# Moving the gate weight load into the projection phase, and rerouting the decode attention output through a token-major DRAM scratch into the mixer

A Trainium2 kernel in raw Bass, reviewed for correctness before it was run.

## The reference

~~~python
import math
import jax, jax.numpy as jnp
from jax import lax
import numpy as np
D_MODEL = 1024
BATCH = 1
SEQ = 1024
DEPTH = 1
DEC_BATCH = 8
DEC_SEQ = 8
PAST_LEN = 4096
PAGE_SIZE = 128
GLA_HEADS = 4
GLA_DV = D_MODEL // (2 * GLA_HEADS)
GLA_DK = GLA_DV // 2
GLA_GATE_RANK = 16
GLA_GATE_NORMALIZER = 16.0
GLA_CHUNK = 64
DIFF_HEADS = 4
DIFF_DV = D_MODEL // (2 * DIFF_HEADS)
DIFF_DH = DIFF_DV // 2
ROPE_THETA = 10000.0
Q_BLOCK = 128
_FF_RAW = -(-8 * D_MODEL // 3)
D_FF = -(-_FF_RAW // 256) * 256
PLE_DIM = 256
EPS = 1e-6
GLA_WIDTH = GLA_HEADS * GLA_DV
DIFF_WIDTH = DIFF_HEADS * DIFF_DV
MIX_WIDTH = GLA_WIDTH + DIFF_WIDTH
IN_SIZES = (GLA_HEADS * GLA_DK, GLA_HEADS * GLA_DK, GLA_WIDTH, GLA_WIDTH, GLA_GATE_RANK,
            DIFF_HEADS * 2 * DIFF_DH, DIFF_HEADS * 2 * DIFF_DH, DIFF_WIDTH)
IN_WIDTH = sum(IN_SIZES)
kernel_name = 'hybrid_gla_diffattn_step'
F32 = jnp.float32
def rmsnorm(x, g):
    xf = x.astype(F32)
    y = xf * lax.rsqrt(jnp.mean(xf * xf, axis=-1, keepdims=True) + EPS)
    return (y * g.astype(F32)).astype(x.dtype)
def rope(x, pos):
    half = x.shape[-1] // 2
    inv = ROPE_THETA ** (-jnp.arange(half, dtype=F32) / half)
    ang = pos.astype(F32)[:, None] * inv[None, :]
    cos = jnp.cos(ang)[:, None, None, :]
    sin = jnp.sin(ang)[:, None, None, :]
    xf = x.astype(F32)
    x1, x2 = xf[..., :half], xf[..., half:]
    return jnp.concatenate([x1 * cos - x2 * sin, x2 * cos + x1 * sin], axis=-1).astype(x.dtype)
def lambda_init_fn(layer_idx):
    return 0.8 - 0.6 * math.exp(-0.3 * layer_idx)
def diff_lambda(lam_params, lam_init):
    lp = lam_params.astype(F32)
    return jnp.exp(jnp.sum(lp[0] * lp[1])) - jnp.exp(jnp.sum(lp[2] * lp[3])) + lam_init
def mixer_inputs(xn, pos, w_in, w_gk2, b_gk, q_norm_g, k_norm_g):
    B, T, _ = xn.shape
    proj = xn @ w_in
    splits = [int(s) for s in np.cumsum(IN_SIZES)[:-1]]
    gq, gk, gv, gg, glr, dq, dk, dv = jnp.split(proj, splits, axis=-1)
    gq = gq.reshape(B, T, GLA_HEADS, GLA_DK) * (GLA_DK ** -0.5)
    gk = gk.reshape(B, T, GLA_HEADS, GLA_DK)
    gv = gv.reshape(B, T, GLA_HEADS, GLA_DV)
    log_a = jax.nn.log_sigmoid((glr @ w_gk2 + b_gk).astype(F32)) / GLA_GATE_NORMALIZER
    log_a = log_a.reshape(B, T, GLA_HEADS, GLA_DK)
    dq = rope(rmsnorm(dq.reshape(B, T, DIFF_HEADS, 2, DIFF_DH), q_norm_g), pos)
    dk = rope(rmsnorm(dk.reshape(B, T, DIFF_HEADS, 2, DIFF_DH), k_norm_g), pos)
    dv = dv.reshape(B, T, DIFF_HEADS, DIFF_DV)
    return (gq, gk, gv, log_a, gg), (dq, dk, dv)
def gla_chunked(q, k, v, log_a, s0):
    B, T, H, DK = q.shape
    DV = v.shape[-1]
    C = min(GLA_CHUNK, T)
    n = -(-T // C)
    pad = n * C - T
    def blocks(a):
        a = jnp.pad(a, ((0, 0), (0, pad), (0, 0), (0, 0)))
        return a.reshape(B, n, C, H, a.shape[-1]).transpose(1, 0, 3, 2, 4)
    causal = jnp.tril(jnp.ones((C, C), dtype=bool))[:, :, None]
    def step(S, blk):
        qb, kb, vb, ab = blk
        qf, kf, vf = qb.astype(F32), kb.astype(F32), vb.astype(F32)
        b = jnp.cumsum(ab.astype(F32), axis=2)
        rel = jnp.where(causal, b[:, :, :, None, :] - b[:, :, None, :, :], -jnp.inf)
        A = jnp.sum(qf[:, :, :, None, :] * kf[:, :, None, :, :] * jnp.exp(rel), axis=-1)
        o = (jnp.einsum('bhts,bhsv->bhtv', A, vf)
             + jnp.einsum('bhtk,bhkv->bhtv', qf * jnp.exp(b), S))
        b_last = b[:, :, -1:, :]
        S = (jnp.exp(b_last[:, :, 0, :])[..., None] * S
             + jnp.einsum('bhsk,bhsv->bhkv', kf * jnp.exp(b_last - b), vf))
        return S, o
    S, o = lax.scan(step, s0.astype(F32), tuple(blocks(a) for a in (q, k, v, log_a)))
    o = o.transpose(1, 0, 3, 2, 4).reshape(B, n * C, H, DV)[:, :T]
    return o.astype(v.dtype), S.astype(s0.dtype)
def diff_attend_prompt(q, k, v, lam):
    B, S, H, _, DH = q.shape
    nb = S // Q_BLOCK
    qb = q.reshape(B, nb, Q_BLOCK, H, 2, DH).transpose(1, 0, 2, 3, 4, 5)
    kpos = jnp.arange(S)
    scale = DH ** -0.5
    def blk(args):
        i, qi = args
        s = jnp.einsum('bqhcd,bkhcd->bhcqk', qi, k).astype(F32) * scale
        qpos = i * Q_BLOCK + jnp.arange(Q_BLOCK)
        s = jnp.where(kpos[None, :] <= qpos[:, None], s, -jnp.inf)
        a = jax.nn.softmax(s, axis=-1)
        w = a[:, :, 0] - lam * a[:, :, 1]
        return jnp.einsum('bhqk,bkhv->bqhv', w.astype(v.dtype), v)
    o = lax.map(blk, (jnp.arange(nb), qb))
    return o.transpose(1, 0, 2, 3, 4).reshape(B, S, H, v.shape[-1])
def diff_attend_sample(q, k, v, lam, k_past, v_past):
    T = q.shape[1]
    P = k_past.shape[1]
    scale = q.shape[-1] ** -0.5
    s_past = jnp.einsum('bqhcd,bkhcd->bhcqk', q, k_past).astype(F32) * scale
    s_new = jnp.einsum('bqhcd,bkhcd->bhcqk', q, k).astype(F32) * scale
    s_new = jnp.where(jnp.tril(jnp.ones((T, T), dtype=bool)), s_new, -jnp.inf)
    a = jax.nn.softmax(jnp.concatenate([s_past, s_new], axis=-1), axis=-1)
    w = (a[:, :, 0] - lam * a[:, :, 1]).astype(v.dtype)
    return (jnp.einsum('bhqk,bkhv->bqhv', w[..., :P], v_past)
            + jnp.einsum('bhqk,bkhv->bqhv', w[..., P:], v))
def mixer_output(gla_o, gla_g, diff_o, lam_init, w_out, gla_norm_g, diff_norm_g):
    B, T = gla_o.shape[:2]
    go = rmsnorm(gla_o, gla_norm_g).reshape(B, T, GLA_WIDTH) * jax.nn.silu(gla_g)
    do = (rmsnorm(diff_o, diff_norm_g) * (1.0 - lam_init)).reshape(B, T, DIFF_WIDTH)
    return jnp.concatenate([go, do], axis=-1) @ w_out
def trunk_layer(x, p, pos, gla_s0, attend, lam_init, attn_norm_g, w_in, w_gk2, b_gk,
                q_norm_g, k_norm_g, lam_params, gla_norm_g, diff_norm_g, w_out,
                ffn_norm_g, w_ffn_gate, w_ffn_up, w_ffn_down, ple_norm_g, w_ple_gate, w_ple_proj):
    xn = rmsnorm(x, attn_norm_g)
    (gq, gk, gv, log_a, gg), (dq, dk, dv) = mixer_inputs(xn, pos, w_in, w_gk2, b_gk,
                                                        q_norm_g, k_norm_g)
    gla_o, gla_s = gla_chunked(gq, gk, gv, log_a, gla_s0)
    lam = diff_lambda(lam_params, lam_init)
    diff_o = attend(dq, dk, dv, lam)
    h = x + mixer_output(gla_o, gg, diff_o, lam_init, w_out, gla_norm_g, diff_norm_g)
    hn = rmsnorm(h, ffn_norm_g)
    h = h + (jax.nn.silu(hn @ w_ffn_gate) * (hn @ w_ffn_up)) @ w_ffn_down
    gate = jax.nn.sigmoid(rmsnorm(h, ple_norm_g) @ w_ple_gate)
    h = h + gate * (p @ w_ple_proj)
    return h, dk, dv, gla_s
def setup_inputs(seed: int = 0) -> dict:
    key = jax.random.key(seed)
    ks = iter(jax.random.split(key, 40))
    n_pages = PAST_LEN // PAGE_SIZE
    n_pool = (DEC_BATCH * n_pages * 5) // 4
    def nrm(shape, scale):
        return jax.random.normal(next(ks), shape, F32) * scale
    def gain(shape):
        return 1.0 + 0.05 * jax.random.normal(next(ks), shape, F32)
    perm = jax.random.permutation(next(ks), n_pool)
    page_table = perm[:DEC_BATCH * n_pages].reshape(DEC_BATCH, n_pages).astype(jnp.int32)
    return {
        'x_prompt': nrm((BATCH, SEQ, D_MODEL), 1.0),
        'x_sample': nrm((DEC_BATCH, DEC_SEQ, D_MODEL), 1.0),
        'p_prompt': nrm((DEPTH, BATCH, SEQ, PLE_DIM), 1.0),
        'p_sample': nrm((DEPTH, DEC_BATCH, DEC_SEQ, PLE_DIM), 1.0),
        'cache_k': nrm((DEPTH, n_pool, PAGE_SIZE, DIFF_HEADS, 2, DIFF_DH), 1.0),
        'cache_v': nrm((DEPTH, n_pool, PAGE_SIZE, DIFF_HEADS, DIFF_DV), 1.0),
        'state_gla': nrm((DEPTH, DEC_BATCH, GLA_HEADS, GLA_DK, GLA_DV), 1.0),
        'page_table': page_table,
        'attn_norm_g': gain((DEPTH, D_MODEL)),
        'w_in': nrm((DEPTH, D_MODEL, IN_WIDTH), D_MODEL ** -0.5),
        'w_gk2': nrm((DEPTH, GLA_GATE_RANK, GLA_HEADS * GLA_DK), GLA_GATE_RANK ** -0.5),
        'b_gk': nrm((DEPTH, GLA_HEADS * GLA_DK), 0.1),
        'q_norm_g': gain((DEPTH, DIFF_DH)),
        'k_norm_g': gain((DEPTH, DIFF_DH)),
        'lam_params': nrm((DEPTH, 4, DIFF_DH), 0.1),
        'gla_norm_g': gain((DEPTH, GLA_DV)),
        'diff_norm_g': gain((DEPTH, DIFF_DV)),
        'w_out': nrm((DEPTH, MIX_WIDTH, D_MODEL), MIX_WIDTH ** -0.5),
        'ffn_norm_g': gain((DEPTH, D_MODEL)),
        'w_ffn_gate': nrm((DEPTH, D_MODEL, D_FF), D_MODEL ** -0.5),
        'w_ffn_up': nrm((DEPTH, D_MODEL, D_FF), D_MODEL ** -0.5),
        'w_ffn_down': nrm((DEPTH, D_FF, D_MODEL), D_FF ** -0.5),
        'ple_norm_g': gain((DEPTH, D_MODEL)),
        'w_ple_gate': nrm((DEPTH, D_MODEL, D_MODEL), D_MODEL ** -0.5),
        'w_ple_proj': nrm((DEPTH, PLE_DIM, D_MODEL), PLE_DIM ** -0.5),
    }
def reference(x_prompt, x_sample, p_prompt, p_sample, cache_k, cache_v, state_gla, page_table,
              attn_norm_g, w_in, w_gk2, b_gk, q_norm_g, k_norm_g, lam_params, gla_norm_g,
              diff_norm_g, w_out, ffn_norm_g, w_ffn_gate, w_ffn_up, w_ffn_down, ple_norm_g,
              w_ple_gate, w_ple_proj):
    B, S, _ = x_prompt.shape
    DB, T, _ = x_sample.shape
    n_pages = page_table.shape[1]
    past_len = n_pages * PAGE_SIZE
    pos_prompt = jnp.arange(S)
    pos_sample = past_len + jnp.arange(T)
    hp, hs = x_prompt, x_sample
    kp_l, vp_l, gp_l, ks_l, vs_l, gs_l = [], [], [], [], [], []
    for i in range(DEPTH):
        lam_init = lambda_init_fn(i)
        weights = (attn_norm_g[i], w_in[i], w_gk2[i], b_gk[i], q_norm_g[i], k_norm_g[i],
                   lam_params[i], gla_norm_g[i], diff_norm_g[i], w_out[i], ffn_norm_g[i],
                   w_ffn_gate[i], w_ffn_up[i], w_ffn_down[i], ple_norm_g[i], w_ple_gate[i],
                   w_ple_proj[i])
        s0 = jnp.zeros((B, GLA_HEADS, GLA_DK, GLA_DV), x_prompt.dtype)
        hp, k_new_p, v_new_p, g_new_p = trunk_layer(hp, p_prompt[i], pos_prompt, s0,
                                                     diff_attend_prompt, lam_init, *weights)
        k_past = cache_k[i, page_table].reshape(DB, past_len, DIFF_HEADS, 2, DIFF_DH)
        v_past = cache_v[i, page_table].reshape(DB, past_len, DIFF_HEADS, DIFF_DV)
        def attend_sample(q, k, v, lam, k_past=k_past, v_past=v_past):
            return diff_attend_sample(q, k, v, lam, k_past, v_past)
        hs, k_new_s, v_new_s, g_new_s = trunk_layer(hs, p_sample[i], pos_sample, state_gla[i],
                                                    attend_sample, lam_init, *weights)
        kp_l.append(k_new_p); vp_l.append(v_new_p); gp_l.append(g_new_p)
        ks_l.append(k_new_s); vs_l.append(v_new_s); gs_l.append(g_new_s)
    new_k_prompt = jnp.stack(kp_l)
    new_v_prompt = jnp.stack(vp_l)
    new_gla_prompt = jnp.stack(gp_l)
    new_k_sample = jnp.stack(ks_l)
    new_v_sample = jnp.stack(vs_l)
    new_gla_sample = jnp.stack(gs_l)
    return (hp, hs, new_k_prompt, new_v_prompt, new_gla_prompt, new_k_sample, new_v_sample, new_gla_sample)
_drawn_inputs = setup_inputs
def setup_inputs(seed=0):
    import zlib
    import numpy as np
    out = dict(_drawn_inputs(seed))
    spreads = {}
    factors = {'gla_norm_g': 3.152, 'ple_norm_g': 24.559, 'q_norm_g': 3.163, 'diff_norm_g': 3.203}
    for name, (base, spread) in spreads.items():
        noise = np.random.default_rng([zlib.crc32(name.encode()), seed]).standard_normal(out[name].shape)
        drawn = base * np.exp(spread * noise) if base else spread * noise
        out[name] = __import__('jax').numpy.asarray(drawn.astype(out[name].dtype))
    for name, factor in factors.items():
        out[name] = (out[name] * factor).astype(out[name].dtype)
    return out
~~~

## The kernel before

This version passed the check below.

Parts that the change does not touch are left out, as marked.

~~~python
import math
from contextlib import ExitStack
import numpy as np
import concourse.bass as bass
from concourse import mybir
F32 = mybir.dt.float32
F32R = mybir.dt.float32r
I32 = mybir.dt.int32
ALU = mybir.AluOpType
ACT = mybir.ActivationFunctionType
AX = mybir.AxisListType
P = 128
D = 1024
NP = 1024
DB, DS = 8, 8
NS = DB * DS
SPAN = 364
T = 3 * SPAN
KT = D // P
H = 4
DK = 64
DV = 128
FF = 2816
PLE = 256
PAST, PAGE = 4096, 128
NPG = PAST // PAGE
POOL = DB * NPG * 5 // 4
EPS = 1e-6
CHUNKS = [(0, 512), (512, 512), (NP, NS)]
TT = NP // P + 1
LAM_INIT = 0.8 - 0.6 * math.exp(0.0)
NEG = -1e30
C_GQ, C_GK, C_GV, C_GG, C_LR = 0, 256, 512, 1024, 1536
C_DQ, C_DK, C_DV = 1552, 2064, 2576
W_IN = 3088
CONST_COLS = {}
# ... lines 37 to 41 left out
N_CONST = _at
GAIN_COLS = {}
# ... lines 44 to 47 left out
N_GAIN = _at
# ... lines 49 to 57 left out
TB = 4 * T
BASE = 16512
O_CONST = BASE
O_RAW = O_CONST + 6144
O_HL = O_RAW + 2 * 4096
O_RB = O_HL + 3 * 8192
O_XH = O_RB + 2 * TB
O_XL = O_XH + KT * TB
O_U = O_XL + KT * TB
END = 229368
def make_memory(nc):
# ... lines 69 to 71 left out
    m.gains, o = m.at("gains", o, [P, N_GAIN])
    m.small, o = m.at("small", o, [P, 256])
    m.eps, o = m.at("eps", o, [P, 1])
    assert o <= O_RAW, o
# ... lines 76 to 79 left out
    m.xlo, _ = m.at("x_lo", O_XL, [P, KT, T], F32R)
    m.x_in, _ = m.at("x_in", O_U, [P, TT, D])
    m.g, o = m.at("gla_in", O_U, [P, 9, T])
    m.cos, o = m.at("cos", O_U + 7 * TB + 16, [P, T])
    m.sin, o = m.at("sin", o, [P, T])
    m.f, o = m.at("feat", o, [P, 2, T])
# ... lines 86 to 115 left out
def input_projection(nc, io, m, ps, scr, sems):
# ... lines 117 to 126 left out
    w_scaled = sems("p1_w_scaled")
    w_hi = sems("p1_w_hi")
    w_lo = sems("p1_w_lo")
    product_done = sems("p1_product_done")
    evacuated = sems("p1_evacuated")
    filled = sems("p1_filled")
    taken = sems("p1_taken")
    squared = sems("p1_squared")
    ln_done = sems("p1_ln_done")
    rs_done = sems("p1_rs_done")
    normed = sems("p1_normed")
    trig_in = sems("p1_trig_in")
    cos_done = sems("p1_cos_done")
    sin_done = sems("p1_sin_done")
    roped = sems("p1_roped")
    swapped = [sems(f"p1_swapped{u}") for u in range(2)]
    stored = [sems(f"p1_stored{u}") for u in range(2)]
    qk_stored = [sems(f"p1_qk_stored{u}") for u in range(2)]
    ident = const(m, "ident")
    dense, misc = ps["dense"], ps["misc"]
    x_banks = [misc[0], misc[1], ps["all"][:, 2, :], ps["all"][:, 5, :]]
    ssx = m.small[:, 0:16]
    lnx = m.small[:, 16:32]
    rsx = m.small[:, 32:48]
    groups = [(0, 4), (4, 8), (8, 9)]
    thirds = [(0, 3), (3, 6), (6, 9)]
    NT = 25
    XT = 3 * KT
# ... lines 155 to 172 left out
    with nc.Block() as block:
        @block.sync
        def _(sp):
# ... lines 176 to 182 left out
            def v_dst(t):
                new, smp = (io["new_v_prompt"], io["new_v_sample"]) if t < 4 else (scr["gv_p"], scr["gv_s"])
                c = t % 4 * DV
                return new.rearrange("(j p) c -> p j c", p=P)[:, :, c:c + DV], smp[:, c:c + DV]
# ... lines 187 to 195 left out
                    sp.dma_start(m.gains[:, :], io["gains"]).then_inc(gains_in, 16)
            sp.dma_start(m.x_in[0:NS, 8, :], io["x_sample"].rearrange("b s d -> (b s) d")).then_inc(x_ins[4], 16)
            load(0, 0, col_of(0))
            load(1, 1, col_of(1))
            for s in range(0, 20):
                u = s % 2
                sp.wait_ge(w_lo, s + 1)
                load(s + 2, u, col_of(s + 2))
                if s == 4:
                    sp.wait_ge(filled, XT)
                    sp.dma_start(m.cos[:, :], io["cos"]).then_inc(trig_in, 16)
                    sp.dma_start(m.sin[:, :], io["sin"]).then_inc(trig_in, 16)
                if 0 <= s - 2 < 8:
                    store_v(u, XT + 3 * (s - 2) + 3, *v_dst(s - 2))
                t = s - 2
                if 8 <= t < 16:
                    sp.wait_ge(normed, t - 7)
                    for a in range(4):
                        b = a ^ 1
                        sp.dma_start(m.xs[32 * a:32 * a + 32, u, :], m.xn[32 * b:32 * b + 32, u, :]
                                     ).then_inc(swapped[u], 16)
                t = s - 3
                if 8 <= t < 16:
                    sp.wait_ge(roped, t - 7)
                    sp.dma_start(scr["kT"][t - 8] if t < 12 else scr["qT"][t - 12], m.rot[:, t % 2, :]
                                 ).then_inc(qk_stored[t % 2], 16)
                t = s - 4
# ... lines 223 to 461 left out
                if 8 <= t < 16:
                    v = t % 2
                    dve.wait_ge(rs_done, t - 7)
                    dve.scalar_tensor_tensor(m.xn[:, v], m.f[:, v], gain(m, "k" if t < 12 else "q"), m.rs[:, v],
                                             ALU.mult, ALU.mult).then_inc(normed, 1)
                lo(s + 2, s % 2)
            with dve.Fori(0, 2) as i:
                lo(2 * i + 20, 0)
                lo(2 * i + 21, 1)
            lo(24, 0)
def gla_memory(m):
    o = O_RB
    m.gk2, o = m.at("gk2", o, [16, 2 * P])
    m.gv, o = m.at("gla_v", o, [P, TT - 1, H * DV])
    m.gvs, o = m.at("gla_v_sample", o, [NS, H * DV])
    m.b, o = m.at("gla_cum", o, [P, 2, T])
    m.keep, o = m.at("gla_keep", o, [P, T])
    m.t1, o = m.at("gla_t1", o, [P, 2, T])
    m.t2, o = m.at("gla_t2", o, [P, 2, T])
    m.dq, o = m.at("gla_dq", o, [P, 2, NP + NS])
    m.og, o = m.at("gla_o", o, [P, TT, H * DV])
    assert o <= O_U, o
    o = O_U + 9 * TB + 32
    m.eq, o = m.at("gla_eq", o, [P, 2, 2, NP + NS])
    m.e5, o = m.at("gla_e5", o, [P, 2, 2, 5, P])
# ... lines 487 to 504 left out
def gla(nc, io, m, ps, scr, sems):
    CH, SUB = P, 32
    NC = NP // CH
    NSUB = CH // SUB
    q_of, k_of, gate_of, low = 0, 2, 4, 8
    SC = DK ** -0.5
    names = ("loaded v_loaded s_loaded z_done sp_abs sp_min sp_exp sp_ln la_done keep_set cum_done dq_done eq_done "
             "dec_done zeroed e_ready k_ready q0_ready q1_ready scores kd_turned masked kd_copied o_done state_done s_updated "
             "o_copied es_in es_exp sk_ready s_scores s_masked s_kd s_o s_vblk s_state s_scaled s_added "
# ... lines 514 to 517 left out
    kd_bank = dense[0][:, 0, 0:2 * P].rearrange("p (r c) -> p r c", r=2)
    def o_bank(u):
        return dense[u][:, 1, :]
    def st_bank(u):
        return dense[u][:, 2, :]
    def squares(n):
        if n == 0:
            return m.eq[:].rearrange("p a k t -> p (a k t)")[:, 0:(TT - 1) * H * DV]
        return m.e5[0:NS].rearrange("p a b c d -> p (a b c d)")[:, 0:H * DV]
    with nc.Block() as block:
        @block.sync
        def _(sp):
            sp.dma_start(m.gk2[:, :], io["w_gk2"][0]).then_inc(s["loaded"], 16)
            sp.dma_start(m.gv[:, :, :], scr["gv_p"].rearrange("(c p) f -> p c f", p=P)).then_inc(s["v_loaded"], 16)
            sp.dma_start(m.gvs[:, :], scr["gv_s"]).then_inc(s["v_loaded"], 16)
            for pr in range(2):
                sp.dma_start(m.s0[:, pr], io["state_gla"][0, :, 2 * pr:2 * pr + 2].rearrange("b h k v -> (h k) b v")
                             ).then_inc(s["s_loaded"], 16)
            sp.wait_ge(s["s_updated"], 4 * NC + 1)
            for pr in range(2):
                sp.dma_start(io["new_gla_prompt"][2 * pr:2 * pr + 2].rearrange("h k v -> (h k) v"), m.s[:, pr]
                             ).then_inc(s["stored"], 16)
            sp.wait_ge(s["s_added"], H)
            for pr in range(2):
                sp.dma_start(io["new_gla_sample"][:, 2 * pr:2 * pr + 2].rearrange("b h k v -> (h k) b v"),
# ... lines 543 to 545 left out
        def _(gp):
# ... lines 547 to 553 left out
            for b in range(DB):
                gp.memset(m.blk[:, b, DS * b:DS * b + DS], 1.0).then_inc(s["blk_set"], 1)
            def keys(c, u):
                gp.wait_ge(s["e_ready"], c * 10 + 10)
# ... lines 558 to 577 left out
        def _(act):
# ... lines 579 to 598 left out
            for pr in range(2):
# ... lines 600 to 602 left out
                act.activation(m.dec[:, pr, 0:NC], m.b[:, pr, CH - 1:NP:CH], ACT.Exp).then_inc(s["dec_done"], 1)
                act.activation(m.dec[:, pr, 8:8 + DB], m.b[:, pr, NP + DS - 1:NP + NS:DS], ACT.Exp
                               ).then_inc(s["dec_done"], 1)
            def copy_kd(c, u):
# ... lines 607 to 642 left out
        def _(pe):
            pe.wait_ge(s["loaded"], 16)
            for pr in range(2):
                for c in range(3):
                    ins = pe.matmul(dense[pr][:, c, 0:SPAN], m.gk2[:, pr * P:pr * P + P],
                                    m.g[0:16, low, c * SPAN:c * SPAN + SPAN], start=True, stop=True)
                ins.then_inc(s["z_done"], 1)
# ... lines 650 to 736 left out
        def _(dve):
# ... lines 738 to 740 left out
            dve.memset(m.keep[:, 0:NP:CH], 0.0).then_inc(s["keep_set"], 1)
            dve.memset(m.keep[:, NP:NP + NS:DS], 0.0).then_inc(s["keep_set"], 1)
            for pr in range(2):
                dve.wait_ge(s["sp_abs"], pr + 1)
# ... lines 745 to 749 left out
            for pr in range(2):
# ... lines 751 to 760 left out
                dve.tensor_tensor(m.dq[:, pr, 0:NP].rearrange("p (c n) -> p c n", n=SUB), v,
                                  v[:, :, SUB // 2 - 1:SUB // 2].broadcast_to([P, NP // SUB, SUB]), ALU.subtract
                                  ).then_inc(s["dq_done"], 1)
                v = m.b[:, pr, NP:NP + NS].rearrange("p (c n) -> p c n", n=DS)
                dve.tensor_tensor(m.dq[:, pr, NP:NP + NS].rearrange("p (c n) -> p c n", n=DS), v,
                                  v[:, :, DS // 2 - 1:DS // 2].broadcast_to([P, DB, DS]), ALU.subtract
                                  ).then_inc(s["dq_done"], 1)
            def queries(c, u, kind):
# ... lines 769 to 805 left out
            for pr in range(2):
                v = m.b[:, pr, NP:NP + NS].rearrange("p (c n) -> p c n", n=DS)
                dve.tensor_tensor(m.t2[:, pr, 0:NS].rearrange("p (c n) -> p c n", n=DS),
                                  v[:, :, DS - 1:DS].broadcast_to([P, DB, DS]), v, ALU.subtract
                                  ).then_inc(s["es_in"], 1)
            update(NC - 1, 1)
# ... lines 812 to 862 left out
            dve.wait_ge(s["s_ocopied"], 1)
            last = m.og[0:NS, TT - 1, :]
            dve.tensor_tensor(squares(1), last, last, ALU.mult).then_inc(s["og_sq"], 1)
            dve.wait_ge(s["og_sq"], 1)
            dve.tensor_reduce(m.og_ss[0:NS, TT - 1, :], squares(1).rearrange("p (g v) -> p g v", v=DV), AX.X, ALU.add
                              ).then_inc(s["og_ss"], 1)
            dve.wait_ge(s["og_rstd"], 2)
            v = last.rearrange("p (h v) -> p h v", v=DV)
            dve.tensor_tensor(v, v, m.og_ss[0:NS, TT - 1, :].unsqueeze(2).broadcast_to([NS, H, DV]), ALU.mult
                              ).then_inc(s["og_normed"], 1)
# ... lines 873 to 879 left out
def attention_memory(m):
# ... lines 881 to 887 left out
    m.ak, o = m.at("att_k", o, [P, H, T])
    m.av, o = m.at("att_v", o, [P, TT - 1, H * DV])
    m.ap, o = m.at("att_p", o, [P, 2, 2, NP])
    m.wt, o = m.at("att_wt", o, [P, 2, NP])
    assert o <= O_U + 4 * TB, o
    o = both
    m.kt, o = m.at("dec_kt", o, [P, 2, H, 4 * PAGE])
    m.ss, o = m.at("dec_s", o, [P, PAST + NS])
    m.vr, _ = m.at("dec_v", O_RAW, [P, 4, 4, H * P])
    m.vs, o = m.at("dec_new_v", o, [P, H * DV])
    m.pts, o = m.at("dec_pt", o, [P, 2, 4, P])
    m.ptn, o = m.at("dec_ptn", o, [P, P])
    m.os, o = m.at("dec_os", o, [32, DB, DV])
    assert o <= O_U + 4 * TB, o
    o = O_U + 8 * TB + 32
    m.kr, o = m.at("dec_k", o, [P, 4, 4, H * P])
    m.kts, o = m.at("dec_new_k", o, [P, H, NS])
    m.qs, o = m.at("dec_q", o, [P, H, NS])
    m.qb, o = m.at("dec_qb", o, [P, H, 32])
    m.pg, o = m.at("dec_p", o, [P, 2, 4 * PAGE])
    m.pn, o = m.at("dec_pn", o, [P, P])
    m.seen, o = m.at("dec_seen", o, [P, NS])
    m.osc, o = m.at("dec_osc", o, [P, DV])
    m.a_o, o = m.at("att_o", o, [P, TT, H * DV])
    m.mg = m.small[:, 64:64 + KT]
    m.a_ss, o = m.at("att_o_ss", o, [P, TT, H])
    m.osq, _ = m.at("att_o_sq", O_U, [P, TT - 1, H * DV])
    assert o <= END, o
def load_pages(eng, m, cache, ring, sem, b, g):
# ... lines 917 to 922 left out
def prompt_attention(nc, io, m, ps, scr, sems):
# ... lines 924 to 926 left out
    NB = NP // P
    units = [(h, i) for h in range(H) for i in range(NB)]
    NU = len(units)
    ident = const(m, "ident")
    def small(n):
        return units[n][1] < 4
    def at(n):
        return 512 * (n % 2) if small(n) else 0
    def alone(n):
        return not small(n) or units[n][1] == 0
    both = ps["all"][:, 0:4, :].rearrange("p (c b) n -> p c (b n)", c=2)
    wt_banks = ps["all"][:, 6:8, :].rearrange("p b n -> p (b n)")
    SC = DK ** -0.5
# ... lines 940 to 946 left out
    with nc.Block() as block:
        @block.sync
        def _(sp):
            for h in range(H):
                sp.dma_start(m.aq[:, h, :], scr["qT"][h]).then_inc(qk_in[h], 16)
                sp.dma_start(m.ak[:, h, :], scr["kT"][h]).then_inc(qk_in[h], 16)
                if h == 0:
                    sp.dma_start(m.lam[:, :, :], io["lam_params"].broadcast_to([P, 4, DK])).then_inc(s["lam_in"], 16)
                    sp.dma_start(m.table[:, :], io["page_table"].rearrange("(o b) n -> o (b n)", o=1)
                                 ).then_inc(table_in, 16)
                    sp.dma_start(m.av[:, :, :], io["new_v_prompt"].rearrange("(c p) f -> p c f", p=P)
                                 ).then_inc(s["v_in"], 16)
            sp.dma_start(m.kts[:, :, :], scr["kT"][:, :, NP:NP + NS].rearrange("h p t -> p h t")).then_inc(new_in, 16)
            sp.dma_start(m.qs[:, :, :], scr["qT"][:, :, NP:NP + NS].rearrange("h p t -> p h t")).then_inc(new_in, 16)
            sp.wait_ge(table_in, 16)
            for g in range(4):
                load_pages(sp, m, io["cache_k"], m.kr, k_in, 0, g)
        @block.gpsimd
        def _(gp):
# ... lines 966 to 968 left out
            for h in range(H):
                gp.wait_ge(s["o_copied"], NB * (h + 1))
                v = m.a_o[:, 0:NB, h * DV:h * DV + DV]
                gp.tensor_tensor(m.osq[:, 0:NB, h * DV:h * DV + DV], v, v, ALU.mult).then_inc(s["squared"], 1)
        @block.scalar
        def _(act):
# ... lines 975 to 984 left out
            def out(n):
                h, i = units[n]
                act.wait_ge(s["o_done"], n + 1)
                act.activation(m.a_o[:, i, h * DV:h * DV + DV], ps["all"][:, 4 + n % 2, 0:DV], ACT.Copy,
                               scale=rcp[:, n % 2, 0:1]).then_inc(s["o_copied"], 1)
            exps(0, 0)
# ... lines 991 to 1077 left out
                dve.reciprocal(rcp[:, u, :], sums[:, u, :]).then_inc(s["rcp_done"], 1)
                dve.wait_ge(s["rcp_done"], 2 * n + 1)
                dve.scalar_tensor_tensor(rcp[:, u, 1:2], rcp[:, u, 1:2], neg_lam, sums[:, u, 0:1], ALU.mult, ALU.mult
                                         ).then_inc(s["rcp_done"], 1)
                dve.wait_ge(s["rcp_done"], 2 * n + 2)
                dve.scalar_tensor_tensor(m.ap[:, u, 0, 0:w], m.ap[:, u, 1, 0:w], rcp[:, u, 1:2], m.ap[:, u, 0, 0:w],
                                         ALU.mult, ALU.add).then_inc(s["w_done"], 1)
                if n + 1 < NU:
                    maxima(n + 1, 1)
            sums_of(H - 1)
def decode_attention(nc, io, m, ps, scr, sems):
    names = ("table_in new_in new_v_in zero_done qb_ready k_turned act_kt dve_kt s_full s_max s_taken mx negm exp_done expn_done "
             "pt_turned pt_taken pv_done ptn_turned ptn_taken pvn_done final merged os_copied os_stored os_in "
             "scale_set pln prstd pnormed")
    s = {n: sems("p4_" + n) for n in names.split()}
    k_in = [sems(f"p4_k_in{r}") for r in range(4)]
    v_in = [sems(f"p4_v_in{r}") for r in range(4)]
    w_out_in = [sems(f"p5_w_in{u}") for u in range(2)]
    w_out_scaled, gain_set = sems("p5_w_scaled"), sems("p5_gain_set")
    ident = const(m, "ident")
    bank = lambda n: ps["all"][:, n, :]
    S_BANK, PT_BANK, O_BANK, F_BANK = 4, 5, 6, 7
    NG = NPG // 4
    NA = 3
    SC = DK ** -0.5
    mx, esum, ssum, cs, negm = (m.sc[:, 24:33], m.sc[:, 34:43], m.sc[:, 44:46], m.sc[:, 46:48], m.sc[:, 48:50])
    neg_lam = m.sc[:, 20:21]
    def ahead(keys, b, g):
        if g + 1 < NG:
            keys(b, g + 1)
        elif not isinstance(b, int) or b + 1 < DB:
# ... lines 1109 to 1113 left out
    with nc.Block() as block:
        @block.gpsimd
        def _(gp):
            def load_v(b, g):
                gp.wait_ge(s["pv_done"], b * NG + (g + 1))
                load_pages(gp, m, io["cache_v"], m.vr, v_in, b, g)
            for g in range(4, NG):
# ... lines 1121 to 1130 left out
        def _(sp):
# ... lines 1132 to 1134 left out
                load_pages(sp, m, io["cache_k"], m.kr, k_in, b, g)
            for g in range(4, NG):
                load_k(0, g)
            with sp.Fori(0, DB - 1) as i:
                for g in range(NG):
                    load_k(i + 1, g)
            sp.wait_ge(s["pv_done"], DB * NG - NG + 5 + 4)
            for u in range(2):
                sp.dma_start(m.raw[:, u], io["w_out"].rearrange("o (k p) n -> p (o k) n", p=P)[:, :, u * P:u * P + P]
                             ).then_inc(w_out_in[u], 16)
            sp.wait_ge(s["os_copied"], DB + 1)
            for h in range(H):
                sp.dma_start(scr["os"][:, h].rearrange("b t v -> t b v"), m.os[DS * h:DS * h + DS, :, :]
                             ).then_inc(s["os_stored"], 16)
            sp.wait_ge(s["os_stored"], 16 * H)
            for b in range(DB):
                sp.dma_start(m.a_o[DS * b:DS * b + DS, TT - 1, :].rearrange("t (h v) -> t h v", v=DV),
                             scr["os"][b].rearrange("h t v -> t h v")).then_inc(s["os_in"], 16)
        @block.scalar
        def _(act):
            def evac(b, g):
                for h in range(NA):
                    act.wait_ge(s["k_turned"], b * (4 * NG) + (4 * g + h + 1))
                    if not (isinstance(b, int) and b == 0 and g < 2):
                        act.wait_ge(s["s_full"], b * 9 + (g - 1 if g >= 2 else g - 2))
                    act.activation(m.kt[:, g % 2, h, :], bank(h), ACT.Copy).then_inc(s["act_kt"], 1)
            def exps(b, g):
                if g == 0:
                    act.wait_ge(s["negm"], b + 1)
                    act.wait_ge(s["final"], b * 4 + 1)
                act.wait_ge(s["pt_turned"], b * NG + (g + 1))
                src = m.ss[:, 512 * g:512 * g + 512]
                act.activation(m.pg[:, g % 2, :], src, ACT.Exp, scale=SC, bias=negm[:, 0:1],
                               accum_out=esum[:, g:g + 1]).then_inc(s["exp_done"], 1)
            def exp_new(b):
                act.wait_ge(s["ptn_turned"], b + 1)
                src = m.ss[:, PAST:PAST + NS]
                act.activation(m.pn[:, 0:NS], src, ACT.Exp, scale=SC, bias=negm[:, 0:1],
                               accum_out=esum[:, NG:NG + 1]).then_inc(s["expn_done"], 1)
            def copy_os(b):
                act.wait_ge(s["merged"], b + 2)
                dst = m.os[:, bass.ds(b, 1), :].rearrange("p o n -> p (o n)")
                act.activation(dst, bank(F_BANK)[0:32, 0:DV], ACT.Copy).then_inc(s["os_copied"], 1)
            act.sem_inc(s["os_copied"], 1)
            act.activation(m.a_ss[:, 0:TT - 1, :], m.a_ss[:, 0:TT - 1, :], ACT.Ln, scale=1.0 / DV, bias=m.eps[:, :]
                           ).then_inc(s["pln"], 1)
# ... lines 1181 to 1200 left out
        def _(pe):
            pe.sem_inc(s["pt_turned"], 2)
            pe.sem_inc(s["ptn_turned"], 1)
            pe.sem_inc(s["pvn_done"], 1)
            pe.sem_inc(s["merged"], 1)
            pe.sem_inc(s["pv_done"], 4)
            pe.wait_ge(s["new_in"], 32)
            pe.wait_ge(s["zero_done"], 3)
# ... lines 1209 to 1235 left out
            def turn_p(b, g):
                pe.wait_ge(s["exp_done"], b * NG + (g + 1))
                if g:
                    pe.wait_ge(s["pt_taken"], b * NG + g)
                else:
                    pe.wait_ge(s["ptn_taken"], b + 1)
                for p in range(4):
                    ins = pe.transpose(bank(PT_BANK)[:, p * P:p * P + P], m.pg[:, g % 2, p * P:p * P + P], ident)
                ins.then_inc(s["pt_turned"], 1)
            def values(b, g):
                pe.wait_ge(s["pt_taken"], b * NG + (g + 1))
                pe.wait_ge(v_in[g % 4], b * 128 + (64 * (g // 4) + 64))
                if g == 0:
                    pe.wait_ge(s["final"], b * 4 + 1)
                for p in range(4):
                    for h in range(H):
                        ins = pe.matmul(bank(O_BANK)[32 * h:32 * h + 32, 0:DV], m.pts[:, g % 2, p, 32 * h:32 * h + 32],
                                        m.vr[:, g % 4, p, h * P:h * P + P], start=g == 0 and p == 0, stop=False,
                                        tile_position=(0, 32 * h), skip_group_check=True)
                ins.then_inc(s["pv_done"], 1)
            def new_values(b):
                if not isinstance(b, int) or b == DB - 2:
                    pe.wait_ge(s["new_v_in"], 16)
                pe.wait_ge(s["expn_done"], b + 1)
                pe.wait_ge(s["pt_taken"], b * NG + NG)
                pe.transpose(bank(PT_BANK)[:, 0:P], m.pn[:, :], ident).then_inc(s["ptn_turned"], 1)
                pe.wait_ge(s["ptn_taken"], b + 2)
                for h in range(H):
                    ins = pe.matmul(bank(O_BANK)[32 * h:32 * h + 32, 0:DV], m.ptn[:, 32 * h:32 * h + 32],
                                    m.vs[:, h * DV:h * DV + DV], start=False, stop=True,
                                    tile_position=(0, 32 * h), skip_group_check=True)
                ins.then_inc(s["pvn_done"], 1)
            def merge(b):
                pe.wait_ge(s["final"], b * 4 + 5)
                pe.wait_ge(s["os_copied"], b + 1)
                pe.matmul(bank(F_BANK)[0:32, 0:DV], const(m, "merge"), m.osc[:, :], start=True, stop=True
                          ).then_inc(s["merged"], 1)
            turn_keys(0, 0)
            for g in range(NG):
# ... lines 1275 to 1293 left out
        def _(dve):
# ... lines 1295 to 1312 left out
            def queries(b):
                dve.tensor_copy(m.seen[:, :], m.consts[:, bass.ds((CONST_COLS["past"][0] + 56) - b * DS, NS)]
                                ).then_inc(s["qb_ready"], 1)
                for c in range(2):
                    r = slice(DK * c, DK * c + DK)
                    dve.tensor_copy(m.qb[r, :, DS * c:DS * c + DS], m.qs[r, :, bass.ds(b * DS, DS)]
                                    ).then_inc(s["qb_ready"], 1)
            def evac(b, g):
# ... lines 1321 to 1345 left out
            def take_p(b, g):
                dve.wait_ge(s["pt_turned"], b * NG + (g + 3))
                dve.wait_ge(s["pv_done"], b * NG + (g + 3))
                dve.tensor_copy(m.pts[:, g % 2].rearrange("p a b -> p (a b)"), bank(PT_BANK)).then_inc(s["pt_taken"], 1)
            def take_new_p(b):
                dve.wait_ge(s["ptn_turned"], b + 2)
                dve.wait_ge(s["pvn_done"], b + 1)
                dve.tensor_copy(m.ptn[:, :], bank(PT_BANK)[:, 0:P]).then_inc(s["ptn_taken"], 1)
            def finalize(b):
                dve.wait_ge(s["expn_done"], b + 1)
                dve.tensor_reduce(ssum[:, 0:1], esum, AX.X, ALU.add).then_inc(s["final"], 1)
                dve.wait_ge(s["final"], b * 4 + 2)
                dve.reciprocal(ssum[:, 0:1], ssum[:, 0:1]).then_inc(s["final"], 1)
                dve.wait_ge(s["final"], b * 4 + 3)
                dve.tensor_tensor(cs[:, 1:2], ssum[:, 0:1], cs[:, 0:1], ALU.mult).then_inc(s["final"], 1)
                dve.wait_ge(s["final"], b * 4 + 4)
                dve.wait_ge(s["pvn_done"], b + 2)
                dve.wait_ge(s["merged"], b + 1)
                dve.tensor_scalar(m.osc[:, :], bank(O_BANK)[:, 0:DV], cs[:, 1:2], None, ALU.mult).then_inc(s["final"], 1)
            queries(0)
            evac(0, 0)
# ... lines 1367 to 1386 left out
def dense_memory(m):
    m.h, o = m.at("h", O_U, [P, KT, T])
    second = O_U + KT * TB + 32
    m.xr, o = m.at("x_again", second, [P, TT, D])
    assert o <= second + 38400, o
    m.osqs, _ = m.at("sample_o_sq", O_U, [P, H * DV])
    m.hhi, o = m.at("h_hi", second, [P, KT, T], F32R)
    m.hlo, _ = m.at("h_lo", O_XL, [P, KT, T], F32R)
# ... lines 1395 to 1440 left out
                       bias=m.eps[:, :]).then_inc(s["rb_ln"], 1)
    act.wait_ge(s["rb_ln"], 3)
    act.activation(m.rb, m.rb, ACT.Exp, scale=-0.5).then_inc(s["rb_done"], 1)
def mixer(nc, io, m, ps, scr, sems):
    names = ("w_scaled w_hi w_lo product_done evacuated g_hi g_lo o_sq o_ss o_ln o_rstd o_normed o_turned o_hi "
             "o_lo pad_set x_turned h_hi h_sq h_sum")
    s = {n: sems("p5_" + n) for n in names.split()}
    w_in = [sems(f"p5_w_in{u}") for u in range(2)]
    x_in = [sems(f"p5_x_in{g}") for g in range(3)]
    x_taken = [sems(f"p5_x_taken{u}") for u in range(2)]
    ffn_w_in = [sems(f"p6_w_in{u}") for u in range(2)]
    ffn_w_scaled = sems("p6_w_scaled")
    os_in = sems("p4_os_in")
    dense, misc = ps["dense"], ps["misc"]
    ident = const(m, "ident")
    w_dram = io["w_out"].rearrange("o (k p) n -> p (o k) n", p=P)
    groups = [(0, 4), (4, 8), (8, 9)]
    x_steps = [(k, g) for k in range(KT) for g in range(3)]
    last = m.a_o[0:NS, TT - 1, :]
    last_ss = m.a_ss[0:NS, TT - 1, :]
    with nc.Block() as block:
        @block.sync
        def _(sp):
            for g, (a, b) in enumerate(groups[:2]):
                sp.dma_start(m.xr[:, a:b, :], io["x_prompt"][0, a * P:b * P, :].rearrange("(j p) d -> p j d", p=P)
                             ).then_inc(x_in[g], 16)
            sp.dma_start(m.xr[0:NS, 8, :], io["x_sample"].rearrange("b s d -> (b s) d")).then_inc(x_in[2], 16)
            with sp.Fori(0, 3) as i:
                for u in range(2):
                    sp.wait_ge(s["w_lo"], 2 * i + (u + 1))
                    sp.dma_start(m.raw[:, u], w_dram[:, :, bass.ds(2 * i * P + (2 + u) * P, P)]).then_inc(w_in[u], 16)
            for u, name in enumerate(("w_ffn_gate", "w_ffn_up")):
                sp.wait_ge(s["w_lo"], 7 + u)
                sp.dma_start(m.raw[:, u], io[name].rearrange("o (k p) n -> p (o k) n", p=P)[:, :, 0:P]
                             ).then_inc(ffn_w_in[u], 16)
        @block.gpsimd
# ... lines 1477 to 1528 left out
        def _(pe):
            def turn_o(j):
# ... lines 1531 to 1535 left out
                for h in range(H):
                    ins = pe.transpose(misc[j % 2][:, h * P:h * P + w], m.a_o[0:w, j, h * DV:h * DV + DV],
                                       ident[0:w, 0:w])
                ins.then_inc(s["o_turned"], 1)
# ... lines 1540 to 1578 left out
        def _(dve):
# ... lines 1580 to 1584 left out
                dve.wait_ge(s["o_hi"], j + 1)
                dve.tensor_tensor(m.xlo[:, 4:8, j * P:j * P + w],
                                  misc[j % 2].rearrange("p (h t) -> p h t", t=P)[:, :, 0:w],
                                  f32(m.xhi[:, 4:8, j * P:j * P + w]), ALU.subtract).then_inc(s["o_lo"], 1)
            def lo(n, u):
                dve.wait_ge(s["w_hi"], n + 1)
                dve.tensor_tensor(m.wlo[:, u], m.raw[:, u], f32(m.whi[:, u]), ALU.subtract).then_inc(s["w_lo"], 1)
            lo(0, 0)
            for h in range(H):
                g_lo(h)
            dve.memset(f32(m.xhi[:, 4:8, NP + NS:T]), 0.0).then_inc(s["pad_set"], 1)
            dve.memset(f32(m.xlo[:, 4:8, NP + NS:T]), 0.0).then_inc(s["pad_set"], 1)
            dve.wait_ge(os_in, 16 * DB)
            dve.tensor_tensor(m.osqs[0:NS, :], last, last, ALU.mult).then_inc(s["o_sq"], 1)
            dve.wait_ge(s["o_sq"], 1)
            dve.tensor_reduce(last_ss, m.osqs[0:NS, :].rearrange("p (h v) -> p h v", v=DV), AX.X, ALU.add
                              ).then_inc(s["o_ss"], 1)
            for j in range(4):
                o_lo(j)
            dve.wait_ge(s["o_rstd"], 1)
            v = last.rearrange("p (h v) -> p h v", v=DV)
            dve.tensor_tensor(v, v, last_ss.unsqueeze(2).broadcast_to([NS, H, DV]), ALU.mult).then_inc(s["o_normed"], 1)
            for j in range(4, TT):
                o_lo(j)
            lo(1, 1)
# ... lines 1610 to 1635 left out
def ffn(nc, io, m, ps, scr, sems):
# ... lines 1637 to 1644 left out
    NGR = FF // (2 * P)
    LAST = NGR - 1
# ... lines 1647 to 1846 left out
def embedding(nc, io, m, ps, scr, sems):
# ... lines 1848 to 1855 left out
    PT = 6
# ... lines 1857 to 2036 left out
def make_tables():
# ... lines 2038 to 2048 left out
    x = np.arange(120) - 56
    seen = (x[None, :] >= 0) & (x[None, :] <= (row % DS)[:, None])
    put("past", np.where(seen | (row >= 16)[:, None], 0.0, NEG))
    s = np.arange(NS)
    put("seq", ((s[:, None] // DS == s[None, :] // DS) & (s[:, None] <= s[None, :])).astype(np.float32))
    put("row_seq", (s[:, None] // DS == np.arange(DB)[None, :]).astype(np.float32))
    col = np.arange(32)
    put("merge", ((i // 32)[:, None] == (col // DS)[None, :]) * (row < 16)[:, None]
        * ((row % DS)[:, None] == (col % DS)[None, :]).astype(np.float32))
    put("sub0", (row < DS).astype(np.float32)[:, None])
    put("sub1", ((row >= DS) & (row < 16)).astype(np.float32)[:, None])
    pos = np.concatenate([np.arange(NP), PAST + np.tile(np.arange(DS), DB), np.zeros(T - NP - NS)]).astype(np.float32)
    half = DK // 2
# ... lines 2062 to 2064 left out
    return t, np.tile(cos, (4, 1)).astype(np.float32), np.concatenate([-sin, sin, -sin, sin]).astype(np.float32)
def step_program(nc, io):
    with ExitStack() as stack:
        m = make_memory(nc)
        gla_memory(m)
        attention_memory(m)
        dense_memory(m)
        banks = stack.enter_context(nc.psum_tensor("psum", [P, 8, 512], F32))
        ps = {"all": banks, "dense": [banks[:, 3 * u:3 * u + 3, :] for u in range(2)],
              "misc": [banks[:, 6 + u, :] for u in range(2)]}
        scr = {name: nc.dram_tensor(f"scratch_{name}", shape, F32, kind="Internal").ap()
               for name, shape in (("gv_p", (NP, H * DV)), ("gv_s", (NS, H * DV)), ("kT", (H, P, T)),
                                   ("qT", (H, P, T)), ("os", (DB, H, DS, DV)))}
        for phases in ((input_projection, gla), (prompt_attention, decode_attention, mixer, ffn, embedding)):
            used = {}
            def semaphore(name):
                if name not in used:
                    used[name] = nc.alloc_semaphore(name=name)
                return used[name]
            for phase in phases:
                phase(nc, io, m, ps, scr, semaphore)
            nc.clear_and_free_semaphores(list(used.values()))
            nc.all_engine_barrier()
_OUTS = [("y_prompt", (1, NP, D), (1, NP, D)), ("y_sample", (DB, DS, D), (DB, DS, D)),
         ("new_k_prompt", (NP, H * P), (1, 1, NP, H, 2, DK)), ("new_v_prompt", (NP, H * DV), (1, 1, NP, H, DV)),
         ("new_gla_prompt", (H, DK, DV), (1, 1, H, DK, DV)),
         ("new_k_sample", (NS, H * P), (1, DB, DS, H, 2, DK)), ("new_v_sample", (NS, H * DV), (1, DB, DS, H, DV)),
         ("new_gla_sample", (DB, H, DK, DV), (1, DB, H, DK, DV))]
def kernel(**inputs):
# ... lines 2094 to 2098 left out
    gains = np.concatenate([by_partition(a["attn_norm_g"]), by_partition(a["ffn_norm_g"]),
                            by_partition(a["ple_norm_g"]), np.tile(by_partition(a["gla_norm_g"]), (1, H)),
                            np.tile(by_partition(a["diff_norm_g"]), (1, H)), np.tile(a["q_norm_g"][0], 2)[:, None],
                            np.tile(a["k_norm_g"][0], 2)[:, None], by_partition(a["b_gk"])], axis=1)
    consts, cos, sin = make_tables()
    host = {name: a[name] for name in ("x_prompt", "x_sample", "p_prompt", "p_sample", "state_gla", "w_in", "w_gk2",
                                       "lam_params", "w_out", "w_ffn_gate", "w_ffn_up", "w_ffn_down", "w_ple_gate",
                                       "w_ple_proj", "page_table")}
# ... lines 2107 to 2110 left out
    for name, v in host.items():
        arrays[f"in_{name}"] = np.ascontiguousarray(v)
        io[name] = nc.dram_tensor(f"in_{name}", v.shape, mybir.dt.from_np(v.dtype), kind="ExternalInput").ap()
    for name, shape, _ in _OUTS:
        io[name] = nc.dram_tensor(f"out_{name}", shape, F32, kind="ExternalOutput").ap()
# ... lines 2116 to 2119 left out
~~~

## The change

The small gate matrix `w_gk2` is fetched during the input projection into the `small` scratch columns, so the GLA phase need not wait for a DMA before its first matmul. The sample attention output is stored to a DRAM scratch already laid out as tokens by heads. One load in the mixer then replaces eight per-sequence loads. The wait for the stores moves from the end of the decode block to the mixer's sync stream, and `m.os` moves to a region that the mixer does not write early, so the stores can overlap the phase change.

~~~diff
--- before.py
+++ after.py
@@ -135,8 +135,9 @@
     ln_done = sems("p1_ln_done")
     rs_done = sems("p1_rs_done")
     normed = sems("p1_normed")
     trig_in = sems("p1_trig_in")
+    gk2_in = sems("p2_loaded")
     cos_done = sems("p1_cos_done")
     sin_done = sems("p1_sin_done")
     roped = sems("p1_roped")
     swapped = [sems(f"p1_swapped{u}") for u in range(2)]
@@ -204,8 +205,9 @@
                 if s == 4:
                     sp.wait_ge(filled, XT)
                     sp.dma_start(m.cos[:, :], io["cos"]).then_inc(trig_in, 16)
                     sp.dma_start(m.sin[:, :], io["sin"]).then_inc(trig_in, 16)
+                    sp.dma_start(m.small[0:16, 0:2 * P], io["w_gk2"][0]).then_inc(gk2_in, 16)
                 if 0 <= s - 2 < 8:
                     store_v(u, XT + 3 * (s - 2) + 3, *v_dst(s - 2))
                 t = s - 2
                 if 8 <= t < 16:
@@ -470,9 +472,9 @@
                 lo(2 * i + 21, 1)
             lo(24, 0)
 def gla_memory(m):
     o = O_RB
-    m.gk2, o = m.at("gk2", o, [16, 2 * P])
+    m.gk2 = m.small[0:16, 0:2 * P]
     m.gv, o = m.at("gla_v", o, [P, TT - 1, H * DV])
     m.gvs, o = m.at("gla_v_sample", o, [NS, H * DV])
     m.b, o = m.at("gla_cum", o, [P, 2, T])
     m.keep, o = m.at("gla_keep", o, [P, T])
@@ -526,9 +528,8 @@
         return m.e5[0:NS].rearrange("p a b c d -> p (a b c d)")[:, 0:H * DV]
     with nc.Block() as block:
         @block.sync
         def _(sp):
-            sp.dma_start(m.gk2[:, :], io["w_gk2"][0]).then_inc(s["loaded"], 16)
             sp.dma_start(m.gv[:, :, :], scr["gv_p"].rearrange("(c p) f -> p c f", p=P)).then_inc(s["v_loaded"], 16)
             sp.dma_start(m.gvs[:, :], scr["gv_s"]).then_inc(s["v_loaded"], 16)
             for pr in range(2):
                 sp.dma_start(m.s0[:, pr], io["state_gla"][0, :, 2 * pr:2 * pr + 2].rearrange("b h k v -> (h k) b v")
@@ -896,9 +897,9 @@
     m.vr, _ = m.at("dec_v", O_RAW, [P, 4, 4, H * P])
     m.vs, o = m.at("dec_new_v", o, [P, H * DV])
     m.pts, o = m.at("dec_pt", o, [P, 2, 4, P])
     m.ptn, o = m.at("dec_ptn", o, [P, P])
-    m.os, o = m.at("dec_os", o, [32, DB, DV])
+    m.os, _ = m.at("dec_os", O_U + 4096, [32, DB, DV])
     assert o <= O_U + 4 * TB, o
     o = O_U + 8 * TB + 32
     m.kr, o = m.at("dec_k", o, [P, 4, 4, H * P])
     m.kts, o = m.at("dec_new_k", o, [P, H, NS])
@@ -1086,14 +1087,15 @@
                     maxima(n + 1, 1)
             sums_of(H - 1)
 def decode_attention(nc, io, m, ps, scr, sems):
     names = ("table_in new_in new_v_in zero_done qb_ready k_turned act_kt dve_kt s_full s_max s_taken mx negm exp_done expn_done "
-             "pt_turned pt_taken pv_done ptn_turned ptn_taken pvn_done final merged os_copied os_stored os_in "
+             "pt_turned pt_taken pv_done ptn_turned ptn_taken pvn_done final merged os_copied "
              "scale_set pln prstd pnormed")
     s = {n: sems("p4_" + n) for n in names.split()}
     k_in = [sems(f"p4_k_in{r}") for r in range(4)]
     v_in = [sems(f"p4_v_in{r}") for r in range(4)]
     w_out_in = [sems(f"p5_w_in{u}") for u in range(2)]
+    os_stored = sems("p4_os_stored")
     w_out_scaled, gain_set = sems("p5_w_scaled"), sems("p5_gain_set")
     ident = const(m, "ident")
     bank = lambda n: ps["all"][:, n, :]
     S_BANK, PT_BANK, O_BANK, F_BANK = 4, 5, 6, 7
@@ -1143,14 +1145,10 @@
                 sp.dma_start(m.raw[:, u], io["w_out"].rearrange("o (k p) n -> p (o k) n", p=P)[:, :, u * P:u * P + P]
                              ).then_inc(w_out_in[u], 16)
             sp.wait_ge(s["os_copied"], DB + 1)
             for h in range(H):
-                sp.dma_start(scr["os"][:, h].rearrange("b t v -> t b v"), m.os[DS * h:DS * h + DS, :, :]
-                             ).then_inc(s["os_stored"], 16)
-            sp.wait_ge(s["os_stored"], 16 * H)
-            for b in range(DB):
-                sp.dma_start(m.a_o[DS * b:DS * b + DS, TT - 1, :].rearrange("t (h v) -> t h v", v=DV),
-                             scr["os"][b].rearrange("h t v -> t h v")).then_inc(s["os_in"], 16)
+                sp.dma_start(scr["os"].rearrange("(b t) (h v) -> h t b v", t=DS, h=H)[h], m.os[DS * h:DS * h + DS, :, :]
+                             ).then_inc(os_stored, 16)
         @block.scalar
         def _(act):
             def evac(b, g):
                 for h in range(NA):
@@ -1449,9 +1447,9 @@
     x_in = [sems(f"p5_x_in{g}") for g in range(3)]
     x_taken = [sems(f"p5_x_taken{u}") for u in range(2)]
     ffn_w_in = [sems(f"p6_w_in{u}") for u in range(2)]
     ffn_w_scaled = sems("p6_w_scaled")
-    os_in = sems("p4_os_in")
+    os_stored, os_in = sems("p4_os_stored"), sems("p5_os_in")
     dense, misc = ps["dense"], ps["misc"]
     ident = const(m, "ident")
     w_dram = io["w_out"].rearrange("o (k p) n -> p (o k) n", p=P)
     groups = [(0, 4), (4, 8), (8, 9)]
@@ -1460,8 +1458,10 @@
     last_ss = m.a_ss[0:NS, TT - 1, :]
     with nc.Block() as block:
         @block.sync
         def _(sp):
+            sp.wait_ge(os_stored, 16 * H)
+            sp.dma_start(last, scr["os"]).then_inc(os_in, 16)
             for g, (a, b) in enumerate(groups[:2]):
                 sp.dma_start(m.xr[:, a:b, :], io["x_prompt"][0, a * P:b * P, :].rearrange("(j p) d -> p j d", p=P)
                              ).then_inc(x_in[g], 16)
             sp.dma_start(m.xr[0:NS, 8, :], io["x_sample"].rearrange("b s d -> (b s) d")).then_inc(x_in[2], 16)
@@ -1593,9 +1593,9 @@
             for h in range(H):
                 g_lo(h)
             dve.memset(f32(m.xhi[:, 4:8, NP + NS:T]), 0.0).then_inc(s["pad_set"], 1)
             dve.memset(f32(m.xlo[:, 4:8, NP + NS:T]), 0.0).then_inc(s["pad_set"], 1)
-            dve.wait_ge(os_in, 16 * DB)
+            dve.wait_ge(os_in, 16)
             dve.tensor_tensor(m.osqs[0:NS, :], last, last, ALU.mult).then_inc(s["o_sq"], 1)
             dve.wait_ge(s["o_sq"], 1)
             dve.tensor_reduce(last_ss, m.osqs[0:NS, :].rearrange("p (h v) -> p h v", v=DV), AX.X, ALU.add
                               ).then_inc(s["o_ss"], 1)
@@ -2073,9 +2073,9 @@
         ps = {"all": banks, "dense": [banks[:, 3 * u:3 * u + 3, :] for u in range(2)],
               "misc": [banks[:, 6 + u, :] for u in range(2)]}
         scr = {name: nc.dram_tensor(f"scratch_{name}", shape, F32, kind="Internal").ap()
                for name, shape in (("gv_p", (NP, H * DV)), ("gv_s", (NS, H * DV)), ("kT", (H, P, T)),
-                                   ("qT", (H, P, T)), ("os", (DB, H, DS, DV)))}
+                                   ("qT", (H, P, T)), ("os", (NS, H * DV)))}
         for phases in ((input_projection, gla), (prompt_attention, decode_attention, mixer, ffn, embedding)):
             used = {}
             def semaphore(name):
                 if name not in used:
~~~

## The check

The check is the build for the chip, then a run in the instruction-level simulator with its race detector on. The run must end, and the outputs must be finite and agree with the reference within bounds. The ways it can end:

A. it passes
B. a data race: two accesses to the same memory (SBUF, PSUM or DRAM) that nothing orders, a PSUM bank conflict among them
C. a semaphore race: a wait that different increments can meet, or an increment or clear that is not ordered with a wait and can change what the wait sees
D. deadlock or hang: instructions wait on each other for ever, whether the build finds the cycle, the simulator stops, or the run times out
E. NaN or inf turns up in an output or on the way
F. wrong values: finite, but they differ from the reference by more than the check allows
G. a read of memory that was never written or still holds another tile's data, or an access out of bounds
H. the build refuses the kernel: no space, an operand or instruction that the hardware rules do not allow, or a check of the builder such as low-precision accumulation
I. the chip stops the program with an error

## The review, before the run

**`m.small` as the home of `gk2`.**
- The projection uses columns 0:48 as `ssx`, `lnx` and `rsx`. The new DMA writes partitions 0:16, columns 0:256, and overwrites them.
- It is issued after `sp.wait_ge(filled, XT)`, with XT = 24, which covers every x transpose. The same wait already lets `m.cos` and `m.sin` overwrite the end of `x_in`.
- `rsx` is a per-token scalar, so it must be applied before tokens move to the free axis. Its readers therefore precede the 24th fill.
- The danger would be a later token-major use of `rsx`, for example on the V tiles. That code is not shown.
- The 256 columns fit exactly, the dtype is unchanged, and the matmul operands still start at partition 0.

**Semaphore `p2_loaded`.**
- Both phases of the first group share the `used` dictionary, so the name resolves to one semaphore if GLA uses the `p2_` prefix. The p1, p4, p5 and p6 prefixes support that.
- There is one DMA of 16 against `pe.wait_ge(s["loaded"], 16)`. The old DMA is gone, so the total is unchanged.
- Any GLA scratch in `m.small` that derives from the gate would be written after `z_done`, hence after PE has read the weights.

**Shift of the GLA buffers.**
- They drop by 1024 bytes. `m.og` now ends at 55424 + 76160 = 131584, below `O_U` = 134048.
- They start at `O_RB` as before, so no new region is touched.

**`m.os` at `O_U + 4096`.**
- It covers `O_U`+4096 to `O_U`+8192 on 32 partitions, below the kept GLA output at `O_U + 4*TB` (+17472).
- `m.osq` covers these bytes in prompt attention, but its last reader, `sums_of(H - 1)`, is in the previous block. Decode already starts with an unguarded `Ln` on `m.a_ss`, so blocks must be ordered.
- The other decode buffers in that list take 39680 bytes from `both`. The prompt buffers from the same start take 75904 and must end by `O_U + 4*TB`, so `both` ≤ 75616. Decode then ends by 115296, clear of `O_U`.
- In the mixer, `m.osqs` covers only `O_U` to +2048, so it does not overlap.

**Stores in flight against `m.h`.**
- This place deserves the least trust. `m.h` covers the bytes of `m.os`, and the stores may still be reading when the mixer starts.
- If x^T is written first, its source `m.xr` is loaded by SP after `sp.wait_ge(os_stored, 16 * H)`, so `x_in` carries the order.
- If a product is evacuated first, it needs the sample columns. Those pass through `o_lo`, `o_normed`, `o_ss` and `os_in`, and `os_in` comes after the same wait.
- Only an early memset of the pad of `m.h` (bytes 4352 to 4368 for k = 0) would escape. The visible pad memsets are on `xhi` and `xlo`.
- The early writes of `xhi` and `xlo` used to meet the old `m.os` address. The move removes that conflict.

**Scratch layout.**
- `"(b t) (h v) -> h t b v"` indexed by h gives [8, 8, 128], matching `m.os[DS*h:DS*h+DS]`, which is t by b by v.
- The merge table puts head h, step t at row 8h + t. Token 8b + t and column 128h + v are what `last` expects.
- The four stores are disjoint.

**Counts.**
- `os_stored` rises 4 × 16 = 64, and the wait is 64 before the load is issued. That orders the DRAM write and read.
- `os_in` is one DMA of 16, and DVE waits for 16. The name `p5_os_in` does not collide with the mixer's list.
- All second-group phases share one dictionary, and semaphores are cleared only after the last phase. The prefetch of `p5_w_in` already crosses blocks this way.

**Deadlock.** The mixer's first SP wait depends only on DMAs already issued in decode. The projection's new DMA adds no wait.

**Numerics.** The arithmetic is unchanged. All rows of `m.os` are written for eight sequences before `os_copied` reaches 9.

A 0.87, B 0.06, C 0.01, D 0.01, E 0.01, F 0.015, G 0.01, H 0.01, I 0.005

Forecast: A.

## The result

The version passed the check.

## Which parts matter

Each of these was run through the same check:

- the change without its part at lines 139 to 208 (from `cos_done = sems("p1_cos_done")`) of the kernel before: deadlocked ("DeadlockException: Deadlock detected! / simulate(): machine quiescent with 43 timeline(s) still parked — deadlock: /   core 0 I-2437: parked on SemWait { wait: SyncWait { sync_type: semaphore, id: 161, ant_name: Some("p2_s_updated"), wait_mode: sem_ge_imm, wait_value: Some(33), wait_reg: None }, receive_overhead_ns: 0 }")
- the change without its part at lines 1096 to 1152 (from `w_out_scaled, gain_set = sems("p5_w_scaled"), sems("p5_gain_set")`) of the kernel before: was refused by the build ("ValueError: Input dims and shape must have the same length. input_dims = [["b"], ["t"], ["v"]], input_shape = [64] /   line 2119, in kernel: step_program(nc, io) /   line 2088, in step_program: phase(nc, io, m, ps, scr, semaphore)")
- the change without its part at lines 1453 to 1464 (from `os_in = sems("p4_os_in")`) of the kernel before: deadlocked ("DeadlockException: Deadlock detected! / simulate(): machine quiescent with 64 timeline(s) still parked — deadlock: /   core 0 I-10482: parked on SemWait { wait: SyncWait { sync_type: semaphore, id: 188, ant_name: Some("p4_os_in"), wait_mode: sem_ge_imm, wait_value: Some(16), wait_reg: None }, receive_overhead_ns: 7 }")

## Why

The version passed with the race detector on. Three of its parts were left out in turn, and each of those versions failed the check. The other points below rest on the code.

**The moved `w_gk2` load.** Without the part that issues it in the projection, the run deadlocked.
- In code order, PE's first instruction in the GLA block is `pe.wait_ge(s["loaded"], 16)`, with `z_done` after it. SP issues its loads and then reaches `sp.wait_ge(s["s_updated"], 4 * NC + 1)`. With NC = 8 that is 33, the value in the message.
- The message prints one parked wait, without its engine; name and value match SP's. That PE holds it back through the missing 16 is inferred, since no other visible instruction raises `loaded`.
- The name `p2_s_updated` confirms the prefix. So `sems("p2_loaded")` in the projection and `s["loaded"]` in GLA are one semaphore of one `used` dictionary.

**`m.small` columns.**
- The load overwrites `ssx`, `lnx` and `rsx` on partitions 0:16. It is issued after `sp.wait_ge(filled, XT)`, with XT = 24. How `filled` follows the last use of `rsx` is in lines left out. The passing run reported no race.
- Issuing it before the last use of `rsx` could corrupt the row scales (not run).
- `m.mg` later uses columns 64:72 of the same buffer, but it is defined among the buffers of the second group of phases; its writer is in lines left out. `nc.all_engine_barrier()` stands between the groups.

**The scratch layout.** Without the new store code, the build refused the kernel. The old `scr["os"][:, h]` on an (NS, H*DV) tensor has shape [64], and the three-letter pattern does not fit it. This shows that shape and stores must change together. It says nothing about ordering at run time.

**The load in the mixer.** Without the part that holds it and the name `p5_os_in`, the run deadlocked on `p4_os_in` at 16.
- In code order, DVE reaches `dve.wait_ge(os_in, 16)` after the pad memsets, and the mixer's SP stream would come to nothing that raises that semaphore.
- The eight decode loads that once raised it are gone, so there is no holder to wait for. With the part present, one DMA raises `p5_os_in` by 16 and DVE waits for 16.

**Stores against the load.** Four stores raise `p4_os_stored` by 64, and `sp.wait_ge(os_stored, 16 * H)` waits for 64 before the load is issued. A smaller wait, or none, would let the load read scratch still being written (not run).

**The place of `m.os`.**
- It now covers `O_U`+4096 to +8192, apart from `xhi` and `xlo`, which the mixer writes. `m.osqs` ends at `O_U`+2048.
- At its old place in the decode list it could meet early mixer writes while the stores were still reading. Leaving out the move was not run.
- `m.h` does cover the new bytes: columns from 1024 on of k = 0, and columns up to 955 of k = 1. SP loads `m.xr` after the 64 wait, which orders any `m.h` write that depends on that load.

**Not settled.** The first writer of `m.h`, the last reader of `rsx`, and the need for the `m.os` move are shown by no run alone. The deletions prove that increments and shapes must be present, not that each wait is tight.

## On a chip

A simulator pass does not time real DMAs. The Trainium skill's "DMA: Bandwidth & Descriptors" says that two DMAs on one engine or queue are not ordered, and that only the full semaphore count means all data has landed. The waits for 64 and 16 meet that rule, but no chip run is shown.

## The review in hindsight

The forecast was right. The deciding step was to count the moved handshakes across their blocks: `os_stored` at 64 against 64, `os_in` at 16 against 16, and the single 16 on `p2_loaded`. The two deadlocked runs show that two of these increments, on `p2_loaded` and on `os_in`, cannot be spared. The inference that GLA uses the `p2_` prefix was confirmed by the name in the message.

Two steps were thinner than they read. The bound `both` ≤ 75616 counts 75904 bytes of prompt buffers. The visible list (`m.ak`, `m.av`, `m.ap`, `m.wt`) is 58432 bytes, so the rest must be a buffer in lines left out. With the visible bytes alone, `both` ≤ 93088 and the decode list ends by 132768, still below `O_U` = 134048. The conclusion therefore holds without that assumption.

The pass over `m.small` also did not name `m.mg`, which shares columns 64:72 with the gate weights. The barrier between the groups closes it if `m.mg` is first written in the second group; the barrier's line is visible, the writer of `m.mg` is not.

Calling the stores in flight against `m.h` the least trusted place was fair. The order there depends on code not shown, and the review argued it for two possible first writers and named an early memset of the pad of `m.h` as the case that would escape.

## What to carry to other kernels

When a DMA moves to another phase, match its semaphore by full name and shared dictionary. Then compare the total of increments with the consumer's wait: two of the runs above deadlocked as soon as the moved increment was missing. When a DRAM scratch changes shape, change every slice and rearrange of it too, since the build refused the half-changed version. When one DMA reads what another wrote, wait for the full completion count before issuing it, as the Trainium skill's DMA page asks.
